# One transformer block with delta-rule mixer and seven-product feed-forward

A Trainium2 kernel in Tile, and a series of changes to it. Each change is traced through the code, then its result is given.

The kernel runs one modulated transformer block over 2048 prompt tokens and 32 sample tokens: RMS norms, a delta-rule and gating mixer, a squared-ReLU feed-forward and a final norm. The large matrix products use high and low F32R parts (`mm3`), and the feed-forward walks `NB` = 4 token batches, most of them with seven products on weight quadrants and stored sums of them instead of eight on the quadrants alone. Every instruction is first recorded by `Program.op` with the regions it reads and writes; predecessors come from those regions, and a scheduler then picks the order in which the recorded functions are issued. SBUF slots, slabs, PSUM banks and DRAM scratch tiles each sit behind a `Mem`, and rings such as `self.draw`, `self.dw` and `self.fbanks` hand out places in turn. An op on the pseudo-engine `NONE` names a whole slot or bank as its output when a new tile takes that place.

## The inputs

The reference program's inputs, by name, type and shape:

~~~text
x_prompt: float32 [1, 2048, 1024]
x_sample: float32 [1, 32, 1024]
c_prompt: float32 [1, 1024]
c_sample: float32 [1, 1024]
state_conv: float32 [1, 1, 3, 1536]
state_delta: float32 [1, 1, 4, 128, 128]
ada_w: float32 [1, 1024, 6144]
ada_b: float32 [1, 6144]
norm_mix_g: float32 [1, 1024]
norm_ffn_g: float32 [1, 1024]
w_in: float32 [1, 1024, 3080]
sgu_norm_g: float32 [1, 512]
sgu_w: float32 [1, 4, 128, 128]
sgu_b: float32 [1, 4, 128]
conv_w: float32 [1, 4, 1536]
dt_bias: float32 [1, 4]
a_log: float32 [1, 4]
dn_norm_g: float32 [1, 128]
w_out: float32 [1, 1024, 1024]
w_up: float32 [1, 1024, 4096]
w_down: float32 [1, 4096, 1024]
final_norm_g: float32 [1024]
~~~

## The kernel

This version passes the check below. Parts that the changes do not touch are left out, as marked.

~~~python
import heapq
import numpy as np
import concourse.bass as bass
import concourse.tile as tile
from concourse import mybir
F32 = mybir.dt.float32
F32R = mybir.dt.float32r
AF = mybir.ActivationFunctionType
ALU = mybir.AluOpType
ET = mybir.EngineType
PSUM = bass.MemoryType.PSUM
DRAM = bass.MemoryType.DRAM
P = 128
D = 1024
KT = 8
NP_ = 2048
NS = 32
T = NP_ + NS
H = 4
EPS = 1e-6
NEG = -1.0e30
GROUPS = [[(0, 512), (512, 512)], [(0, 400), (400, 400), (800, 256)]]
T0 = [0, 1024]
TW = [1024, 1056]
CHUNKS = [list(range(0, 8)), list(range(8, 17))]
WZ = 260
G = 260
NB = T // (2 * G)
SETTLE = 6
SLABW = 8 * WZ
NC_ = 17
SLOT = 1056
HALF = 528
NSLOT = 28
PE, DVE, ACT, POOL, DMA, NONE = range(6)
TABLES = {AF.Silu: "silu", AF.Gelu_apprx_tanh: "gelu", AF.Exp: "exp", AF.Ln: "ln"}
DMA_LATENCY = 3500
SPARE = 400
ROW_SPARE = 1200
LATENCY = {(PE, DVE): 230, (PE, ACT): 230, (PE, POOL): 230, (DVE, PE): 380, (DVE, DVE): 130, (DVE, ACT): 160,
           (DVE, POOL): 190, (DVE, DMA): 150, (ACT, PE): 370, (ACT, DVE): 175, (ACT, ACT): 180, (ACT, POOL): 210,
           (ACT, DMA): 150, (POOL, PE): 390, (POOL, DVE): 100, (POOL, ACT): 130, (POOL, POOL): 130, (POOL, DMA): 100}
PORT = 100
CHAIN, INV, LOCAL, EVAC, GEMM, IDLE = range(6)
ORDER = [list(range(10)), [0, 2, 3, 4, 5, 6, 7, 1, 8, 9]]
def segs(hf, g):
    o, w = GROUPS[hf][g]
    if hf == 1 and g == 2:
        return [(0, w - NS, 0), (w - NS, NS, 1)]
    return [(0, w, 0)]
class Mem:
    def __init__(self, n, p=P, whole=False):
        self.arr = np.empty((n, p), np.uint8)
        self.reads, self.writes = [], []
        self.all = Region(self.arr) if whole else None
    def view(self, lo, shape, real):
        n = int(np.prod(shape[1:]))
        a = self.arr[lo : lo + n].reshape(tuple(shape[1:]) + (self.arr.shape[1],))
        a = np.moveaxis(a, -1, 0)[: shape[0]]
        return View(self, a, a, real, ())
    def read(self, reg, i, preds):
        preds.update(j for r, j in self.writes if r.meets(reg))
        self.reads.append((reg, i))
# ... lines 64 to 80 left out
    def covers(self, o):
        return self.dense and self.lo <= o.lo and o.hi <= self.hi
    def meets(self, o):
        if self.lo >= o.hi or o.lo >= self.hi:
            return False
        return (self.dense and o.dense) or np.shares_memory(self.a, o.a)
class View:
    def __init__(self, mem, reg, sh, real, steps):
        self.mem, self.reg, self.sh, self.real, self.steps = mem, reg, sh, real, steps
    @property
    def region(self):
        return self.mem.all or Region(self.reg)
    @property
    def whole(self):
        return self.mem.all is not None
    @property
    def shape(self):
        return self.sh.shape
    @property
    def n(self):
        return int(np.prod(self.sh.shape[1:]))
    def step(self, name, sh, reg, *a, **k):
        return View(self.mem, reg, sh, self.real, self.steps + ((name, a, k),))
    def __getitem__(self, ix):
        sh = self.sh[ix]
        return self.step("__getitem__", sh, sh if self.reg is self.sh else self.reg, ix)
    def re(self, pat, **k):
# ... lines 108 to 128 left out
        return self.step("rearrange", np.broadcast_to(np.uint8(0), shape), self.reg, pat, **k)
    def bc(self, shape):
        return self.step("broadcast_to", np.broadcast_to(np.uint8(0), shape), self.reg, list(shape))
    def pbc(self, n):
        return self.step("partition_broadcast", np.broadcast_to(np.uint8(0), (n,) + self.shape), self.reg, n)
    def f32(self):
        return self.step("bitcast", self.sh, self.reg, F32)
    @property
    def ap(self):
        x = self.real()
        for name, a, k in self.steps:
            x = getattr(x, name)(*a, **k)
        return x
def R(x):
    return x.ap if isinstance(x, View) else x
class Op:
    __slots__ = ("eng", "cost", "lat", "fn", "npred", "succ", "prio", "table", "port", "ready", "start", "spare")
    def __init__(self, eng, cost, lat, fn, prio, table):
        self.eng, self.cost, self.lat, self.fn, self.prio, self.table = eng, cost, lat, fn, prio, table
        self.npred, self.succ, self.ready, self.start = 0, [], 0.0, 0.0
        self.spare = SPARE if eng == PE and prio == GEMM else 0.0
class Program:
    def __init__(self):
        self.ops = []
        self.prio = EVAC
    def at(self, prio):
        prog = self
        class At:
            def __enter__(self):
                self.old, prog.prio = prog.prio, prio
            def __exit__(self, *a):
                prog.prio = self.old
        return At()
    def op(self, eng, cost, fn, outs, ins, lat=0.0, table=None, after=()):
        i = len(self.ops)
        preds = set(after)
        for v in ins:
            if isinstance(v, View):
                v.mem.read(v.region, i, preds)
        for v in outs:
            if isinstance(v, View):
                v.mem.write(v.region, i, preds)
        preds.discard(i)
        o = Op(eng, cost, lat, fn, self.prio, table)
        views = [v for v in list(outs) + list(ins) if isinstance(v, View)]
        o.port = len(views) > len(outs) and (eng == POOL or eng == DVE and not any(v.whole for v in views))
        o.npred = len(preds)
        for j in preds:
            self.ops[j].succ.append(i)
        self.ops.append(o)
        return i
    def schedule(self):
# ... lines 181 to 191 left out
        def release(i, t):
# ... lines 193 to 195 left out
            else:
                heapq.heappush(wait[o.eng], (t, i))
        def finish(i, start, end):
            o = ops[i]
            o.start = start
# ... lines 201 to 215 left out
        while True:
            best = None
            for e in range(5):
# ... lines 219 to 224 left out
                if wait[e]:
                    at, i = wait[e][0]
                    at = max(free[e], at, shared if ops[i].port else 0.0)
                    t = at if t is None else min(t, at)
# ... lines 229 to 258 left out
class Kern:
    def __init__(self, tc, i, o):
        self.tc, self.nc, self.i, self.o = tc, tc.nc, i, o
        self.p = Program()
    def act(self, out, in_, func, scale=None, bias=None, accum=None):
        nc = self.nc
        c = (52 if in_.whole else 94) + 0.833 * out.n
        kw = {}
        for name, v in (("scale", scale), ("bias", bias), ("accum_out", accum)):
            if v is not None:
                kw[name] = v
                c += 93 if isinstance(v, View) else 0
        self.p.op(ACT, c, lambda: nc.scalar.activation(out=R(out), in_=R(in_), func=func, **{k: R(v) for k, v in kw.items()}),
                  [out, accum], [in_, scale, bias], table=TABLES.get(func))
    def _e(self, eng):
        return self.nc.gpsimd if eng == POOL else self.nc.vector
    def tt(self, out, a, b, op, eng=DVE):
        n = out.n
        if eng == DVE:
            c = 68 + 1.042 * n
        elif op == ALU.pow:
            c = 300 + 165 * n
        else:
            c = 150 + (1.65 if op == ALU.mult and n < 300 else 2.1 if n < 400 else 2.35) * n
        e = self._e(eng)
        self.p.op(eng, c, lambda: e.tensor_tensor(out=R(out), in0=R(a), in1=R(b), op=op), [out], [a, b])
    def stt(self, out, a, s, b, op0, op1):
        nc = self.nc
        c = 68 + 1.042 * out.n + (62 if isinstance(s, View) else 0)
        self.p.op(DVE, c, lambda: nc.vector.scalar_tensor_tensor(out=R(out), in0=R(a), scalar=R(s), in1=R(b), op0=op0, op1=op1),
                  [out], [a, s, b])
    def ts(self, out, a, s1, op0, s2=None, op1=None, eng=DVE):
        kw = {} if op1 is None else {"op1": op1}
        c = 68 + (1.042 if a.whole else 0.521) * out.n + 62 * sum(isinstance(s, View) for s in (s1, s2))
        if eng == POOL:
            c = 150 + 1.5 * out.n
        e = self._e(eng)
        self.p.op(eng, c, lambda: e.tensor_scalar(out=R(out), in0=R(a), scalar1=R(s1), scalar2=R(s2), op0=op0, **kw),
                  [out], [a, s1, s2])
# ... lines 298 to 304 left out
    def fill(self, out, value, eng=POOL):
        e = self._e(eng)
        self.p.op(eng, 100 + out.n, lambda: e.memset(R(out), value), [out], [])
    def transpose32(self, out, in_):
        nc = self.nc
        self.p.op(DVE, 68 + 1.042 * out.n, lambda: nc.vector.transpose(R(out), R(in_)), [out], [in_])
    def dma(self, out, in_, n=None):
        nc = self.nc
        v = out if isinstance(out, View) else in_
        b = 4 * int(np.prod(v.shape)) if n is None else n
        x = b / 360
        self.p.op(DMA, max(500, x), lambda: nc.sync.dma_start(out=R(out), in_=R(in_)), [out], [in_], lat=DMA_LATENCY + min(0, x - 500))
    def mms(self, calls, cost):
        nc = self.nc
        def fn():
            for out, l, r, kw in calls:
                nc.tensor.matmul(R(out), R(l), R(r), **kw)
        shape = (calls[0][1].shape[0], calls[0][1].n)
        self.p.op(PE, cost, fn, [c[0] for c in calls], [x for c in calls for x in c[1:3]], table=shape)
    def mm(self, out, lhsT, rhs, cost=None, start=True, stop=True, **kw):
        c = cost or 9 + 4 * rhs.n / 2.4
        self.mms([(out, lhsT, rhs, dict(start=start, stop=stop, **kw))], c)
    def tr(self, out, in_, ident):
        nc = self.nc
        self.p.op(PE, 114, lambda: nc.tensor.transpose(R(out), R(in_), R(ident)), [out], [in_, ident])
    def mm3(self, ps, wh, wl, ah, al, first, last, **kw):
        self.mms([(ps, wh, ah, dict(start=first, stop=False, **kw)), (ps, wh, al, dict(start=False, stop=False, **kw)),
                  (ps, wl, ah, dict(start=False, stop=last, **kw))], 3 * (0.443 * ps.n + 5))
    def sbuf(self, name, shape, dtype=F32):
        t = self.per.tile(list(shape), dtype, name=name)
        return Mem(int(np.prod(shape[1:]))).view(0, shape, lambda: t)
    def dram(self, name, shape, dtype=F32):
        t = self.dr.tile(list(shape), dtype, name=name)
        return Mem(int(np.prod(shape[1:])), shape[0]).view(0, shape, lambda: t)
    def slot(self, s, lo, shape):
        n = int(np.prod(shape[1:]))
        assert lo + n <= SLOT, (s, lo, shape)
        box = self.slots[s]
        def real():
            x = box["t"][: shape[0], lo : lo + n]
            if len(shape) == 3:
                x = x.rearrange("p (a b) -> p a b", a=shape[1])
            if len(shape) == 4:
                x = x.rearrange("p (a b c) -> p a b c", a=shape[1], b=shape[2])
            return x
        return box["m"].view(lo, shape, real)
    def era(self, s, dtype):
        box = self.slots[s]
        def fn():
            box["t"] = self.slp.tile([P, SLOT], dtype, tag=f"s{s}", name=f"s{s}")
        self.p.op(NONE, 0.0, fn, [box["m"].view(0, (P, SLOT), None)], [])
    def bank(self, tag):
        ring = self.banks[tag]
        b = ring.pop(0)
        ring.append(b)
        cell = {}
        def fn():
            cell["t"] = self.psp.tile([P, 512], F32, tag=f"b{b}", name=f"{tag}{b}")
        v = self.bmem[b].view(0, (P, 512), lambda: cell["t"])
        self.p.op(NONE, 0.0, fn, [v], [])
        return v
    def ring(self, tag, places, shape):
        self.rings[tag] = [(s, lo) for s, lo in places]
        self.rshape[tag] = shape
    def new(self, tag, shape=None):
        r = self.rings[tag]
        s, lo = r.pop(0)
        r.append((s, lo))
        return self.slot(s, lo, shape or self.rshape[tag])
    def half(self, tag, w=512):
        return self.new(tag, (P, w))
    def slab(self, src, n):
# ... lines 377 to 379 left out
        def fn():
            cell["h"] = self.slabs.tile([P, SLABW], F32R, tag=f"wh{k}", name="wh")
            cell["l"] = self.slabs.tile([P, SLABW], F32R, tag=f"wl{k}", name="wl")
# ... lines 383 to 404 left out
    def next_slab(self):
        cur = self.sn
        self.sn = self.slab(*self.sq.pop(0)) if self.sq else None
        return cur
    def run(self):
        tc, nc = self.tc, self.nc
        engines = {ET.PE, ET.DVE, ET.Activation, ET.Pool, ET.SP}
        with (
            tc.tile_pool(name="per", bufs=1) as self.per,
            tc.tile_pool(name="slabs", bufs=1, reuse_waits="tile") as self.slabs,
            tc.tile_pool(name="slots", bufs=1, reuse_waits="tile") as self.slp,
            tc.tile_pool(name="dram", bufs=1, space=DRAM) as self.dr,
            tc.tile_pool(name="ps", bufs=1, space=PSUM) as self.psp,
# ... lines 418 to 425 left out
    def setup(self):
# ... lines 427 to 471 left out
        rg("vn", [(13, 512), (13, 640)], (P, P))
        sl = self.slot
        self.S = [sl(13, 768, (P, P)), sl(13, 896, (P, P)), sl(14, 0, (P, P)), sl(14, 128, (P, P))]
        self.Ss = sl(14, 256, (P, P))
        self.triu = sl(14, 384, (P, P))
        self.mask = sl(14, 512, (P, P))
        for n, ring in enumerate(("sml", "smc", "smv")):
            rg(ring, [(14, 640 + 48 * n + 16 * e) for e in range(3)], (P, 16))
        self.wsT = sl(15, 0, (P, H, P))
# ... lines 481 to 483 left out
        def small(name, shape, s=16):
            v = sl(s, pos[0], shape)
            pos[0] += v.n
            setattr(self, name, v)
# ... lines 488 to 501 left out
        rg("yo", hv(20), (P, 512))
        self.row = sl(24, 0, (P, SLOT))
        rg("ada", [(s, 0) for s in range(4)], (P, 1024))
        self.raws += [sl(6, 0, (P, SLABW // 2))]
        rg("adr", [(0, 0), (1, 0), (2, 0), (7, 0)], (P, 1024))
        self.arow = sl(13, 0, (P, 512))
        dt = self.dram
        self.kq_d = [dt(f"kq_d{h}", [P, 2, T]) for h in range(H)]
        self.v_d = [dt(f"v_d{h}", [P, T]) for h in range(H)]
        self.z_d = [dt(f"z_d{h}", [P, T]) for h in range(H)]
        self.gc_d = [dt(f"gc_d{f}", [H * 9, P]) for f in range(2)]
        self.pk_d = [[dt(f"pk_d{h}_{b}", [P, 3, 256]) for b in range(9)] for h in range(H)]
        self.us_d = [[dt(f"us_d{h}_{f}", [P, 1024 + NS]) for f in range(2)] for h in range(H)]
        self.h1_d = [dt(f"h1_d{k}", [P, TW[1]]) for k in range(KT)]
        self.nd_d = [[dt(f"nd_d{h}_{f}", [64 + 2 * f, 256]) for f in range(2)] for h in range(H)]
        self.ud_d = [dt(f"ud_d{e}", [9, 4, 1024]) for e in range(2)]
        self.nud = 0
        self.s_d = dt("s_d", [P, H, T])
        self.mix_d = [[dt(f"mix_d{f}_{k}", [P, TW[f]]) for k in range(KT)] for f in range(2)]
        self.x2_d = [dt(f"x2_d{k}", [P, T]) for k in range(KT)]
        self.r2_d = dt("r2_d", [P, T])
        self.th_d = [[dt(f"th_d{e}_{i}", [P, 4, G]) for i in range(7)] for e in range(2)]
        self.su_d = [[[dt(f"su_d{s}_{i}{e}", [P, 512]) for e in range(2)] for i in range(4)] for s in range(16)]
        self.sd_d = [[dt(f"sd_d{u}_{i}", [P, 512]) for i in range(4)] for u in range(16)]
        self.ssq = [None, None]
    def startup(self):
        i, c = self.i, self.dma
        c(self.craw, i["cT"])
        self.act(self.cs, self.craw, AF.Silu)
        self.fill(self.ones, 1.0, DVE)
        self.fill(self.mhalf, -0.5, DVE)
        xr = [[8, 9, 10, 11], [4, 5, 7, 12]]
        x = [[self.slot(s, lo, (P, 512)) for s in xr[g] for lo in (0, HALF)] for g in range(2)]
        load = lambda g: [c(x[g][k], self.x_src(0)(k, 512 * g, 512)) for k in range(KT)]
        row = [self.row[:, 512 * g : 512 * g + 512] for g in range(2)]
        def stats(g):
            acc = row[g]
            self.act(acc, x[g][0], AF.Square)
            for k in range(1, KT):
                sq = self.half("E")
                self.act(sq, x[g][k], AF.Square)
                self.tt(acc, acc, sq, ALU.add, DVE if g == 0 or k % 2 else POOL)
            self.rms_row([acc], 512, acc)
        load(0)
        k1 = self.slot(13, 512, (P, 248))
        c(k1, i["k1"])
        self.adab = k1[:, :96].re("p (j k q) -> p j k q", j=6, k=KT)
        self.cp(self.nrm, k1[:, 96:120].re("p (n k) -> p n k", n=3))
        self.cp(self.ident, k1[:, 120:248])
        stats(0)
        self.sq = self.slab_list()
        self.sn = self.slab(*self.sq.pop(0))
        z = [self.next_slab(), self.sn]
        ps = [self.bank("C") for _ in range(2)]
        for e in range(2):
            self.fill(ps[e], 0.0, DVE)
        zs = [self.bank(t) for t in "gggL"]
        for k in range(KT):
            self.ada_first(k, ps[k % 2])
            self.h_tile(0, 0, k, x[0][k], row[0], self.a1, 0)
            for h in range(H):
                self.gemm_k(zs[h][:, :512], *z[h // 2], h % 2, 0, 0, k)
        for h in range(H):
            self.z_out(0, 0, h, zs[h])
        load(1)
        stats(1)
        for k in range(KT):
            self.h_tile(0, 1, k, x[1][k], row[1], self.a1, 0)
        self.next_slab()
        self.consts()
    def consts(self):
        i = self.i
        ld = lambda v, src: self.dma(v, src, 4 * int(np.prod(v.shape)))
        bc = lambda v, n: self.dma(v, i[n].partition_broadcast(P))
        with self.p.at(GEMM):
            ld(self.wsT, i["wsT"])
            self.fill(self.wsT[64:128, :, 0:64], 0.0)
            bc(self.sgub, "sgub")
            bc(self.sgug, "sgug")
            ld(self.triu, i["triu"])
            ld(self.mask, i["mask"])
            ld(self.convw, i["convw"])
            ld(self.sconv, i["sconv"])
            ld(self.dngc, i["dngc"])
            bc(self.dtb, "dtb")
            bc(self.alog, "alog")
            for h in range(H):
                self.fill(self.S[h], 0.0)
            self.fill(self.halo, 0.0)
            self.fill(self.ab, 0.0)
            zero = self.slot(4, 0, (P, 1024))[:36]
            self.fill(zero, 0.0)
            for d in self.ud_d:
                self.dma(d.re("c a x -> (c a) x"), zero)
            self.fill(self.z0, 0.0)
    def ada_first(self, f, ps):
        ws = []
        for e in range(2):
            w = self.new("ada")
            self.dma(w, self.i["ada0"][f, :, 1024 * e : 1024 * e + 1024])
            ws.append(w)
        for e in range(2):
            self.mms([(ps[32 * s : 32 * s + 2, :256], self.cs[:, 4 * e + s, :], ws[e][:, 256 * s : 256 * s + 256],
                       dict(start=(e == 0), stop=(e == 1), tile_position=(0, 32 * s), skip_group_check=True))
                      for s in range(4)], 480)
        ar = self.arow[:, 256 * (f % 2) : 256 * (f % 2) + 256]
        self.act(ar, ps[:, :256], AF.Copy)
        for e in range(2):
            self.tr(ps[:, 256 + 128 * e : 384 + 128 * e], ar[:, 128 * e : 128 * e + 128], self.ident)
        m = self.modc[:, 0:2, f]
        for s in range(4):
            part = ps[:, 256:512].re("p (e s r) -> p e s r", e=2, s=4)[:, :, s, 0:2]
            self.tt(m, part, self.adab[:, 0:2, f] if s == 0 else m, ALU.add)
        self.ts(self.a1[:, f], m[:, 1], 1.0, ALU.add, self.nrm[:, 0, f : f + 1], ALU.mult)
    def ada(self, j, tag, bank):
        ps = self.bank(bank)
        self.fill(ps, 0.0, DVE)
        for k2 in range(0, KT, 2):
            calls = []
            for k in (k2, k2 + 1):
                ws = []
                for e in range(2):
                    w = self.new(tag)
                    self.dma(w, self.i["adaw"][j - 1, k, :, 1024 * e : 1024 * e + 1024])
                    ws.append(w)
                calls += [(ps[32 * s : 32 * s + 2, :], self.cs[:, k, :], ws[s // 2][:, 512 * (s % 2) : 512 * (s % 2) + 512],
                           dict(start=(k == 0), stop=(k == KT - 1), tile_position=(0, 32 * s), skip_group_check=True))
                          for s in range(4)]
            self.mms(calls, 1750)
        self.act(self.arow, ps, AF.Copy)
        pt = self.bank(bank)
        for b in range(4):
            self.tr(pt[:, 128 * b : 128 * b + 128], self.arow[:, 128 * b : 128 * b + 128], self.ident)
        sel = pt.re("p (b s r) -> p b s r", b=4, s=4)[:, :, :, 0:2]
        v = lambda t: t[:, 2 * j : 2 * j + 2].re("p e (f b) q -> p b (e f) q", f=2)
        for b in range(4):
            self.tt(v(self.modc)[:, b], sel[:, b], v(self.adab)[:, b], ALU.add)
    def scale_col(self, out, kind, n):
        for q in range(2):
            self.stt(out[:, :, q], self.modc[:, kind, :, q], 1.0, self.nrm[:, n, :], ALU.add, ALU.mult)
    def rms_row(self, acc, w, out, spare=0.0):
        ps = self.bank("M")
        calls = []
        for e in range(0, w, P):
            n = min(P, w - e)
            for b, a in enumerate(acc):
                calls.append((ps[:n, e // P : e // P + 1], a[:, e : e + n], self.ones[:, 0:1],
                              dict(start=(b == 0), stop=(b == len(acc) - 1))))
        self.mms(calls, 100 + 110 * len(calls))
        self.p.ops[-1].spare = spare
        r = self.rcol[0]
        self.rcol.append(self.rcol.pop(0))
        full, rest = w // P, w % P
        parts = [(P, slice(0, full))] + ([(rest, slice(full, full + 1))] if rest else [])
        for n, c in parts:
            self.ts(r[:n, c], ps[:n, c], 1.0 / D, ALU.mult, EPS, ALU.add)
            self.tt(r[:n, c], r[:n, c], self.mhalf[:n, c], ALU.pow, POOL)
        pr = self.bank("M")
        for e in range(0, w, P):
            n = min(P, w - e)
            self.tr(pr[:, e : e + n], r[:n, e // P : e // P + 1].bc((n, P)), self.ident[:n, :n])
        if out is None:
            return pr[:, :w]
        self.act(out, pr[:, :w], AF.Copy)
        return out
    def rsqrt_small(self, r, m):
        p, n = m.shape
        self.tt(r, m, self.mhalf[:p, :n], ALU.pow, POOL)
    def x_src(self, hf):
        return lambda k, o, w: self.i["xT"][k, :, T0[hf] + o : T0[hf] + o + w]
    def x_stats(self, hf):
        for g, (o, w) in enumerate(GROUPS[hf]):
            acc = self.xacc[:, :w]
            for k in range(KT):
                x = self.half("E", w)
                self.dma(x, self.x_src(hf)(k, o, w))
                if k == 0:
                    self.act(acc, x, AF.Square)
                else:
                    self.act(x, x, AF.Square)
                    self.tt(acc, acc, x, ALU.add, POOL)
            self.rms_row([acc], w, acc, ROW_SPARE)
            for k in range(KT):
                x = self.half("E", w)
                self.dma(x, self.x_src(hf)(k, o, w))
                self.h_value(hf, g, k, x, acc, self.a1, 0)
                self.dma(self.h1_d[k][:, o : o + w], x)
    def h_tile(self, hf, g, k, x, r, a, kind):
# ... lines 690 to 693 left out
    def split(self, bh, bl, x, eng=DVE):
        self.act(bh, x, AF.Copy)
        self.tt(bl, x, bh.f32(), ALU.subtract, eng)
    def h_value(self, hf, g, k, x, r, a, kind):
        self.tt(x, x, r, ALU.mult, POOL if k % 3 == 2 else DVE)
        for so, sw, q in segs(hf, g):
            s = slice(so, so + sw)
            c, b = a[:, k, q : q + 1], self.modc[:, kind, k, q : q + 1]
            if k % 4 == 1 and not kind:
                self.ts(x[:, s], x[:, s], c, ALU.mult, b, ALU.add, POOL)
            elif kind or k % 4 == 3:
                self.act(x[:, s], x[:, s], AF.Identity, scale=c, bias=b)
            else:
                self.ts(x[:, s], x[:, s], c, ALU.mult, b, ALU.add)
    def h_group(self, hf, g, src, r, a, kind):
        o, w = GROUPS[hf][g]
# ... lines 710 to 720 left out
    def mixers(self):
        for hf in range(2):
            self.v_stage(hf)
            with self.p.at(CHAIN):
                self.gates(hf)
            fm = ["k0", "q0", "v0", "k1", "q1", "v1", "k2", "q2", "v2", "k3", "q3", "v3"]
# ... lines 727 to 759 left out
    def chunk(self, c):
        return (c * P, P) if c < 16 else (NP_, NS)
# ... lines 762 to 906 left out
    def batches(self, hf):
        return [(b, [2 * b, 2 * b + 1]) for b in (range(0, 4) if hf == 0 else range(4, 8))] + ([(8, [16])] if hf else [])
# ... lines 909 to 914 left out
    def delta_local(self, hf, h, nb):
# ... lines 916 to 929 left out
        for b, cl in self.batches(hf):
            n = len(cl)
            t0, w = self.chunk(cl[0])
            W = n * w
# ... lines 934 to 978 left out
    def pk_parts(self, n, w):
        if n == 2:
            return [(slice(0, P), slice(0, 3), slice(0, 256))]
        return [(slice(0, w), slice(0, 1), slice(0, w)), (slice(0, w), slice(1, 3), slice(0, P))]
    def delta_inv(self, hf, h, nb):
# ... lines 984 to 986 left out
        M = nb[:, :1024].re("p (c i) -> p c i", c=8)
# ... lines 988 to 1071 left out
    def delta_chain(self, hf, h):
        c0 = CHUNKS[hf][0]
        nch = len(CHUNKS[hf])
        S = self.S[h]
        bat = self.batches(hf)
        def load(b, cl):
            n = len(cl)
            t0, w = self.chunk(cl[0])
            W = n * w
# ... lines 1081 to 1092 left out
        for bi in range(len(bat)):
# ... lines 1094 to 1096 left out
            if n == 1:
                self.dma(self.o["dp"][h], S)
                S = self.Ss
# ... lines 1100 to 1131 left out
    def delta_out(self, hf, h, cl, of, so, f, t1):
        n = len(cl)
        t0, w = self.chunk(cl[0])
        W = n * w
# ... lines 1136 to 1193 left out
    def fsegs(self, b, g):
        return [(0, G - NS, 0), (G - NS, NS, 1)] if (b, g) == (NB - 1, 1) else [(0, G, 0)]
# ... lines 1196 to 1232 left out
    def turn(self, ring):
        x = ring.pop(0)
        ring.append(x)
        return x
    def raw(self, ring, src):
        x = self.turn(ring)
        self.dma(x, src)
        return x
    def operand(self, ring, x):
        hi, lo = self.turn(ring)
        self.split(hi, lo, x)
        return hi, lo
    def up_weights(self, b, s):
# ... lines 1246 to 1252 left out
        def sum_(i, x):
            if b == 0:
                hl = self.operand(self.uw, x)
                for e in range(2):
                    self.dma(self.su_d[s][i][e], hl[e].f32())
            else:
                hl = self.turn(self.uw)
                for e in range(2):
                    self.dma(hl[e].f32(), self.su_d[s][i][e])
            out.append(hl)
        plain = lambda q, x: out.append(self.operand(self.uw, x if b == 0 else self.raw(self.uraw, quad(q))))
        if b:
            s1 = s2 = s3 = s4 = a11 = a12 = a22 = None
        plain(0, a11)
        sum_(1, s2)
        sum_(0, s1)
        if b == 0:
            s3 = self.turn(self.uraw) if len(self.uraw) > 6 else a11
            self.tt(s3, a11, a21, ALU.subtract, POOL)
        sum_(2, s3)
        if b == 0:
            s4 = s2
            self.tt(s4, a12, s2, ALU.subtract, POOL)
        sum_(3, s4)
        plain(1, a12)
        plain(3, a22)
        return out
    def down_weights(self, b, u):
        quad = lambda q: self.i["w_d"][u, q]
        if self.plain(b, u // 2):
            a = [self.raw(self.draw, quad(q)) for q in range(4)]
            out = [self.operand(self.dw, x) for x in a]
            if b == 0 and u % 2 == 0:
                a11, a12, a21, a22 = a
                for i, (o, x, y, op) in enumerate(((a22, a21, a22, ALU.add), (a21, a11, a21, ALU.subtract),
                                                   (a11, a22, a11, ALU.subtract), (a12, a12, a11, ALU.subtract))):
                    self.tt(o, x, y, op, POOL)
                    self.dma(self.sd_d[u][(0, 2, 1, 3)[i]], o)
            return out
        return self.down_sums(b, u)
    def down_sums(self, b, u):
        quad = lambda q: self.i["w_d"][u, q]
        get = lambda x: self.raw(self.draw, x)
        sd = self.sd_d[u]
        if b == 1 and u % 2:
            a11, a12, a21, a22 = (get(quad(q)) for q in range(4))
            s1, s2 = (self.turn(self.draw) for _ in range(2))
            self.tt(s1, a21, a22, ALU.add, POOL)
            self.dma(sd[0], s1)
            self.tt(a21, a11, a21, ALU.subtract, POOL)
            self.dma(sd[2], a21)
            self.tt(s2, s1, a11, ALU.subtract, POOL)
            self.dma(sd[1], s2)
            for x in (a11, a21, s2, a12, s1, a22):
                yield self.operand(self.dw, x)
            self.tt(a12, a12, s2, ALU.subtract, POOL)
            self.dma(sd[3], a12)
            yield self.operand(self.dw, a12)
        else:
            for x in (quad(0), sd[2], sd[1], quad(1), sd[0], quad(3), sd[3]):
                yield self.operand(self.dw, get(x))
    def plain(self, b, q):
        return b == 0 or (b, q) == (NB - 1, 7)
    def feed_forward(self):
        sl = self.slot
        cell = {}
        def fn():
            for k in range(2):
                cell[k] = [self.slabs.tile([P, SLABW], F32R, tag=f"w{x}{k}", name=f"w{x}") for x in "hl"]
        view = lambda k, e: self.wmem[k][e].view(0, (P, SLABW), lambda: cell[k][e])
        wv = [[view(k, e) for e in range(2)] for k in range(2)]
        self.p.op(NONE, 0.0, fn, [v for w in wv for v in w], [])
        self.uw = [tuple(wv[k][e][:, 512 * j : 512 * j + 512] for e in range(2)) for k in (self.nslab % 2, (self.nslab + 1) % 2) for j in range(4)]
        for s in (3, 4, 5, 8, 9, 10, 11, 17, 18, 19, 20, 24, 27):
            self.era(s, F32R)
        at = lambda n: slice(G * (n // 7), G * (n // 7) + G)
        self.hp = [[(self.BH[n % 7][:, at(n)], self.BL[n % 7][:, at(n)]) for n in range(4 * i, 4 * i + 4)] for i in range(7)]
        piece = lambda v, e: v[:, G * e : G * e + G]
        pairs = [(self.BH[7], self.BL[7])] + [(sl(x, 0, (P, SLOT)), sl(y, 0, (P, SLOT))) for x, y in ((17, 18), (19, 20))]
        pairs = [(piece(x, e), piece(y, e)) for x, y in pairs for e in range(4)]
        pairs += [(piece(x, e), piece(x, e + 2)) for x in (sl(s, 0, (P, SLOT)) for s in (11, 24, 2)) for e in range(2)]
        self.rp8, self.rpa, self.rpb = pairs[:16], pairs[10:], pairs[:10]
        two = lambda s: [sl(s, 512 * e, (P, 512)) for e in range(2)]
        self.dw = [(x, y) for s, t in ((4, 5), (8, 9), (10, 3)) for x, y in zip(two(s), two(t))]
        self.uw.append(tuple(two(27)))
        self.uraw = two(0) + two(1) + two(2)
        self.draw = [self.raw1[0][:, 512 * e : 512 * e + 512] for e in range(2)] + two(21)
        self.acc = [[sl(12 + m // 2, G * (2 * (m % 2) + g), (P, G)) for g in range(2)] for m in range(KT)]
        self.fbanks = list(range(8))
        self.h2_load(0)
        def up(b, s, ops):
            self.ffn_up(b, s, self.up_weights(b, s), ops)
            if (b, s) == (0, 15):
                self.uraw = self.draw = self.draw + self.uraw[:4]
                self.era(2, F32R)
            if s == 8 and b < NB - 1:
                self.h2_values(b + 1)
            if s == 15 and b < NB - 1:
                self.h2_load(b + 1)
        for b in range(NB):
            ops = {}
            for e in range(2):
                up(b, e, ops)
            for q in range(8):
                if (b, q) == (NB - 1, 7):
                    self.dw += self.uw
                if q == SETTLE:
                    self.settle(b)
                then = {}
                for u, _ in enumerate(self.ffn_down8(b, q, ops) if self.plain(b, q) else self.ffn_down(b, q, ops)):
                    if q < 7 and u < 2:
                        up(b, 2 * q + 2 + u, then)
                ops = then
    def take(self):
        b = self.fbanks.pop(0)
        self.banks["f"] = [b]
        return b, self.bank("f")[:, :G]
    def give(self, *banks):
        self.fbanks += [b for b, _ in banks]
    def ffn_up(self, b, s, w, ops):
        e = s % 2
        def product(n, i, ps, start):
            for k in range(4):
                c = slice(128 * k, 128 * k + 128)
                with self.p.at(GEMM):
                    self.mm3(ps[1], w[n][0][:, c], w[n][1][:, c], *self.hp[i][k], start and k == 0, k == 3, skip_group_check=True)
        def place(m, g):
            if self.plain(b, s // 2):
                return self.new("fk")
            return self.new("fr") if e else self.keep[g][m]
        def finish(m, g, t, src=None):
            self.act(t, t if src is None else src, AF.Relu)
            self.act(t, t, AF.Square)
            self.hidden(b, s, m, g, t, ops)
        if s == 0:
            self.keep = [[self.new("fk") for _ in range(2)] for _ in range(2)]
        W = self.take()
# ... lines 1390 to 1392 left out
        Z = self.take()
# ... lines 1394 to 1397 left out
        X = self.take()
# ... lines 1399 to 1401 left out
        Y = self.take()
# ... lines 1403 to 1419 left out
    def hidden(self, b, s, m, g, t, ops):
        def put(name, x):
            ring = self.rp8 if b == 0 else self.rpb if s % 2 else self.rpa
            ops.setdefault(name, {})[m] = self.operand(ring, x)
# ... lines 1424 to 1459 left out
    def ffn_down(self, b, q, ops):
# ... lines 1461 to 1474 left out
        def first(u):
            B1.append([self.take() for _ in range(2)])
            product("B11", B1[u], True, w[u])
            add(B1[u], [2 * u, 2 * u + 1], 0, True)
        for u in range(2):
# ... lines 1480 to 1494 left out
            product("T1", B1[u], False, w[u])
            add(B1[u], hi, 1, last=True)
            product("T4", B2, False, w[u])
            add(B2, hi, 0, last=True)
            self.give(*B2)
            product("B22", B1[u], False, w[u])
            add(B1[u], lo, 1, True, True)
            self.give(*B1[u])
            yield
# ... lines 1504 to 1506 left out
    def ffn_down8(self, b, q, ops):
        w = {}
        for g, u in ((0, 0), (0, 1), (1, 0), (1, 1)) if b else ((0, 0), (1, 0), (0, 1), (1, 1)):
            if u not in w:
                w[u] = self.down_weights(b, 2 * q + u)
            for i in range(2):
                for j in range(2):
                    m = 4 * i + 2 * u + j
                    ps = self.take()
                    for e in range(2):
                        wh, wl = w[u][2 * i + e]
                        for k in range(2):
                            c = slice(256 * k + 128 * j, 256 * k + 128 * j + 128)
                            with self.p.at(GEMM):
                                self.mm3(ps[1], wh[:, c], wl[:, c], *ops[(e, g)][k], e == k == 0, e == k == 1)
                    self.add(b, q, m, g, ps[1], True)
                    self.give(ps)
                    if q == 7:
# ... lines 1525 to 1531 left out
    def square(self, b, m, g):
        end = (b, g) == (NB - 1, 1)
        a = self.acc[m][g]
        if self.ssq[g] is None or self.ssq[g][0] != b:
            sa = self.new("fs")
            self.ssq[g] = [b, sa]
            self.act(sa, a, AF.Square)
            return
        x = self.new("fp" if end and m == 7 else "fx")
        self.act(x, a, AF.Square)
        sa = self.ssq[g][1]
        if end and m in (6, 7):
            self.ssq[g].append(x)
        else:
            self.tt(sa, sa, x, ALU.add, DVE if end else POOL)
    def final(self, b, g, sq):
        t0 = 2 * G * b + G * g
        end = (b, g) == (NB - 1, 1)
        r = self.rms_row(sq, G, None if end else sq[0], 0.0 if end else ROW_SPARE)
        for m in range(KT):
            a, n = self.acc[m][g], self.nrm[:, 2, m : m + 1]
            with self.p.at(GEMM):
                if end:
                    if m % 2 == 0:
                        y = self.slot(6 + m // 4, 2 * G * (m // 2 % 2), (P, 2, G))
                    self.stt(y[:, m % 2], a, n, r, ALU.mult, ALU.mult)
                    if m % 2:
                        self.dma(self.o["yT"][m - 1 : m + 1, :, t0 : t0 + G].rearrange("m p t -> p m t"), y)
                    continue
                if m % 2 == 0 and (b < NB - 1 or m < 6):
                    self.tt(a, a, r, ALU.mult, POOL)
                    self.act(a, a, AF.Copy, scale=n)
                else:
                    self.stt(a, a, n, r, ALU.mult, ALU.mult)
                with self.p.at(LOCAL):
                    self.dma(self.o["yT"][m, :, t0 : t0 + G], a)
def layout(x_prompt, x_sample, c_prompt, c_sample, state_conv, state_delta, ada_w, ada_b, norm_mix_g, norm_ffn_g,
           w_in, sgu_norm_g, sgu_w, sgu_b, conv_w, dt_bias, a_log, dn_norm_g, w_out, w_up, w_down, final_norm_g):
    ac = np.ascontiguousarray
    a = {}
    a["xT"] = np.concatenate([x_prompt[0], x_sample[0]], 0).T.reshape(KT, P, T)
    a["cT"] = np.stack([c_prompt[0], c_sample[0]], -1).reshape(KT, P, 2).transpose(1, 0, 2)
    a["ada0"] = ada_w[0][:, :2048].reshape(KT, P, 2, KT, P).transpose(3, 1, 0, 2, 4).reshape(KT, P, 2048)
    a["adaw"] = ada_w[0][:, 2048:].reshape(KT, P, 2, 2048).transpose(2, 0, 1, 3)
    col = lambda v: v.reshape(-1, P).T
    norms = [col(g) for g in (norm_mix_g[0], norm_ffn_g[0], final_norm_g)]
    a["k1"] = np.concatenate([np.repeat(col(ada_b[0]), 2, 1)] + norms + [np.eye(P, dtype=np.float32)], 1)
    w = w_in[0]
    u, v, q, k, vv, z, ab = (w[:, s:e] for s, e in (
        (0, 512), (512, 1024), (1024, 1536), (1536, 2048), (2048, 2560), (2560, 3072), (3072, 3080)))
    lay = lambda m: m.reshape(KT, P, -1).transpose(1, 0, 2).reshape(P, -1)
    a["w_v"] = np.stack([lay(np.concatenate([v[:, 256 * s : 256 * s + 256], ab[:, 4 * s : 4 * s + 4]], 1)) for s in range(2)])
    hd = lambda m, h: m[:, 128 * h : 128 * h + 128]
    cols = [hd(z, h) for h in range(H)] + [hd(m, h) for h in range(H) for m in (k, q, vv)] + [hd(u, g) for g in range(4)]
    a["w_b"] = np.stack([lay(np.concatenate(cols[2 * s : 2 * s + 2], 1)) for s in range(10)])
    a["w_o"] = np.stack([lay(w_out[0][:, 256 * s : 256 * s + 256]) for s in range(4)])
    a["w_u"] = w_up[0].reshape(2, 4, P, 16, 2, P).transpose(3, 4, 0, 2, 1, 5).reshape(16, 4, P, 512)
    a["w_d"] = w_down[0].reshape(8, 2, 2, P, 2, 2, 2, P).transpose(0, 5, 4, 1, 3, 2, 6, 7).reshape(16, 4, P, 512)
    a["convw"] = conv_w[0].reshape(4, 12, P).transpose(2, 1, 0)
    a["sconv"] = state_conv[0, 0].reshape(3, 12, P).transpose(2, 1, 0)
    a["wsT"] = sgu_w[0].transpose(2, 0, 1)
    a["sgub"] = sgu_b[0].reshape(-1)
    a["sgug"] = sgu_norm_g[0]
    a["dngc"] = dn_norm_g[0].reshape(P, 1)
    a["dtb"] = dt_bias[0]
    a["alog"] = a_log[0]
    a["s0"] = state_delta[0, 0]
    a["triu"] = np.triu(np.ones((P, P), np.float32))
    a["mask"] = np.where(np.triu(np.ones((P, P), bool)), 0.0, NEG).astype(np.float32)
    a["eye16"] = np.eye(16, dtype=np.float32).reshape(-1)
    return {n: ac(t) for n, t in a.items()}
OUTS = {"yT": (KT, P, T), "conv": (2, P, 12, 3), "dp": (H, P, P), "ds": (H, P, P), "sv": (NS, 512)}
def unlayout(r):
    ac = np.ascontiguousarray
    y = r["yT"].reshape(D, T).T
    cv = [ac(r["conv"][q].transpose(2, 1, 0).reshape(1, 1, 3, 1536)) for q in range(2)]
    return (ac(y[:NP_])[None], ac(y[NP_:])[None], cv[0], r["dp"][None, None], cv[1], r["ds"][None, None], r["sv"][None, None])
def body(tc, **aps):
    ins = {n: a for n, a in aps.items() if n not in OUTS}
    Kern(tc, ins, {n: aps[n] for n in OUTS}).run()
def kernel(**inputs):
# ... lines 1613 to 1616 left out
    aps = {n: nc.dram_tensor(n, a.shape, mybir.dt.from_np(a.dtype), kind="ExternalInput").ap() for n, a in arrays.items()}
    aps.update({n: nc.dram_tensor(n, s, F32, kind="ExternalOutput").ap() for n, s in OUTS.items()})
    with tile.TileContext(nc) as tc:
        body(tc, **aps)
    r = run_bass_kernel_spmd(nc, [arrays], core_ids=[0])
    return unlayout({n: np.asarray(r.results[0][n]) for n in OUTS})
~~~

## The check

Each version is built for the chip and then run in the instruction-level simulator with its race detector on. The run must end, and the outputs must be finite and agree with the reference within bounds. A version can fail by a data race (a PSUM bank conflict among them), a semaphore race, a deadlock, NaN or inf, wrong values, a read of memory that it has not written, or a refusal by the build. The simulator fills memory that was never written with NaN and refuses most reads of bytes that still belong to an earlier tile. Tile gives a tile its slot at its first write; tiles of one tag take their slots in the order in which the code first writes them, while other ready work may be reordered; a deadlock over slots is found when the kernel is built.

## Change 1, to the kernel above

~~~diff
--- before.py
+++ after.py
@@ -1294,7 +1294,7 @@
         quad = lambda q: self.i["w_d"][u, q]
         get = lambda x: self.raw(self.draw, x)
         sd = self.sd_d[u]
-        if b == 1 and u % 2:
+        if b == 1 and u % 2 and u < 8:
             a11, a12, a21, a22 = (get(quad(q)) for q in range(4))
             s1, s2 = (self.turn(self.draw) for _ in range(2))
             self.tt(s1, a21, a22, ALU.add, POOL)
@@ -1316,12 +1316,12 @@
     def feed_forward(self):
         sl = self.slot
         cell = {}
-        def fn():
-            for k in range(2):
-                cell[k] = [self.slabs.tile([P, SLABW], F32R, tag=f"w{x}{k}", name=f"w{x}") for x in "hl"]
+        def fn(k):
+            cell[k] = [self.slabs.tile([P, SLABW], F32R, tag=f"w{x}{k}", name=f"w{x}") for x in "hl"]
         view = lambda k, e: self.wmem[k][e].view(0, (P, SLABW), lambda: cell[k][e])
         wv = [[view(k, e) for e in range(2)] for k in range(2)]
-        self.p.op(NONE, 0.0, fn, [v for w in wv for v in w], [])
+        for k in range(2):
+            self.p.op(NONE, 0.0, lambda k=k: fn(k), wv[k], [])
         self.uw = [tuple(wv[k][e][:, 512 * j : 512 * j + 512] for e in range(2)) for k in (self.nslab % 2, (self.nslab + 1) % 2) for j in range(4)]
         for s in (3, 4, 5, 8, 9, 10, 11, 17, 18, 19, 20, 24, 27):
             self.era(s, F32R)
~~~

The change has `down_sums` at `b == 1` read the stored sums for odd `u` from 9 up instead of forming them, and splits the `feed_forward` slab allocation into one op per `k`. Two things are to be checked: whether every `sd_d[u]` that is read has been written by then, and whether each `cell[k]` is set after its old slab's last use and before its views are used.

`sd_d[u]` has two writers. `down_weights` stores the four sums under `if b == 0 and u % 2 == 0:`, which covers 0, 2, ..., 14. `down_sums` stores them under `if b == 1 and u % 2 and u < 8:`, which now covers 1, 3, 5 and 7. No line writes the tiles of 9, 11, 13 and 15.

`NB` is 2080 // 520 = 4, so at `b == 1` `plain` is false for every `q`, and `down_weights(1, 9)` returns `down_sums(1, 9)`. The new condition is false there, and the `else` loop runs. Its first load is `quad(0)`, an input; its second is `get(sd[2])`, a DMA out of `sd_d[9][2]`. As `q` rises, 9 comes before 11, 13 and 15, so this is the first load from unwritten memory.

In the slab split, each op names both views of `wv[k]` as outputs, `k=k` fixes the index, and later uses of those views meet the same `wmem[k][e]`. That place holds. The load of `sd_d[9][2]` reads a tile made up of NaN.

Verdict: it produces NaN or inf.

Result: the version produced NaN or inf.

~~~text
NonfiniteError: sd_d9_2_379 has 65536 nan elements, 100%
~~~

## Change 2, to the kernel above

This one passes the check and is taken as given; a later change starts from it.

~~~diff
--- before.py
+++ after.py
@@ -664,6 +664,12 @@
             return pr[:, :w]
         self.act(out, pr[:, :w], AF.Copy)
         return out
+    def row_bank(self):
+        if self.fbanks is None:
+            return self.bank("M")
+        b, ps = self.take()
+        self.fbanks.append(b)
+        return ps
     def rsqrt_small(self, r, m):
         p, n = m.shape
         self.tt(r, m, self.mhalf[:p, :n], ALU.pow, POOL)
~~~

## Change 3, on top of change 2

~~~diff
--- before.py
+++ after.py
@@ -1288,7 +1288,7 @@
         if self.plain(b, u // 2):
             a = [self.raw(self.draw, quad(q)) for q in range(4)]
             out = [self.operand(self.dw, x) for x in a]
-            if b == 0 and u % 2 == 0:
+            if b == 0 and (u % 2 == 0 or u > 8):
                 a11, a12, a21, a22 = a
                 for i, (o, x, y, op) in enumerate(((a22, a21, a22, ALU.add), (a21, a11, a21, ALU.subtract),
                                                    (a11, a22, a11, ALU.subtract), (a12, a12, a11, ALU.subtract))):
~~~

The change makes `down_weights` at `b == 0` also form the four weight sums for odd `u` above 8 and store them in `sd_d[u]`. Two things are to be checked: whether the in-place POOL sums overwrite each `self.draw` buffer only after its `operand` split has read it, and whether the later `down_sums` writes and reads of the same `sd_d[u]` stay ordered and consistent.

Four calls of `raw` turn `self.draw`, which holds 4 buffers and later 8, so `a` is four distinct buffers. `operand` then records, for each one, the ACT copy and the subtraction that read it. Only afterwards does the loop record the sums; each names its buffer `o` as an output, so `op` collects predecessors for it through `v.mem.write`. Within the loop, `a21` takes `a11` before `a11` is replaced, and `a12` takes the replaced `a11`. All operands span the same 128 partitions, and the Trainium skill (GPSIMD Engine Reference) gives each Pool core its own 16, so no core reads another's share. The split reads first.

For u = 9, 11, 13 and 15 the stores go to indices 0, 2, 1, 3: a21+a22, a11-a21, a21+a22-a11, and a12 minus that third sum. At `b == 1`, `down_sums` forms the same four expressions from `quad` and stores them at the same indices. It reads no `sd` there. Reads begin at `b == 2`, and `Mem.read` makes every recorded write that meets the tile a predecessor. Both rounds of stores carry the same sums.

Verdict: it passes the check.

Result: the version passed the check.

## Change 4, on top of change 3

~~~diff
--- before.py
+++ after.py
@@ -524,6 +524,7 @@
         self.su_d = [[[dt(f"su_d{s}_{i}{e}", [P, 512]) for e in range(2)] for i in range(4)] for s in range(16)]
         self.sd_d = [[dt(f"sd_d{u}_{i}", [P, 512]) for i in range(4)] for u in range(16)]
         self.ssq = [None, None]
+        self.fbanks = None
     def startup(self):
         i, c = self.i, self.dma
         c(self.craw, i["cT"])
@@ -640,26 +641,23 @@
         for q in range(2):
             self.stt(out[:, :, q], self.modc[:, kind, :, q], 1.0, self.nrm[:, n, :], ALU.add, ALU.mult)
     def rms_row(self, acc, w, out, spare=0.0):
-        ps = self.bank("M")
-        calls = []
-        for e in range(0, w, P):
-            n = min(P, w - e)
-            for b, a in enumerate(acc):
-                calls.append((ps[:n, e // P : e // P + 1], a[:, e : e + n], self.ones[:, 0:1],
-                              dict(start=(b == 0), stop=(b == len(acc) - 1))))
-        self.mms(calls, 100 + 110 * len(calls))
-        self.p.ops[-1].spare = spare
+        at = list(range(0, w - P + 1, P))
+        if w % P:
+            at.append(w - P)
+        ps = self.row_bank()
+        for b, a in enumerate(acc):
+            calls = [(ps[:, j : j + 1], a[:, e : e + P], self.ones[:, 0:1], dict(start=(b == 0 and j == 0), stop=(b == len(acc) - 1), skip_group_check=True))
+                     for j, e in enumerate(at)]
+            self.mms(calls, 100 + 110 * len(calls))
+            self.p.ops[-1].spare = spare
         r = self.rcol[0]
         self.rcol.append(self.rcol.pop(0))
-        full, rest = w // P, w % P
-        parts = [(P, slice(0, full))] + ([(rest, slice(full, full + 1))] if rest else [])
-        for n, c in parts:
-            self.ts(r[:n, c], ps[:n, c], 1.0 / D, ALU.mult, EPS, ALU.add)
-            self.tt(r[:n, c], r[:n, c], self.mhalf[:n, c], ALU.pow, POOL)
-        pr = self.bank("M")
-        for e in range(0, w, P):
-            n = min(P, w - e)
-            self.tr(pr[:, e : e + n], r[:n, e // P : e // P + 1].bc((n, P)), self.ident[:n, :n])
+        n = len(at)
+        self.ts(r[:, :n], ps[:, :n], 1.0 / D, ALU.mult, EPS, ALU.add)
+        self.tt(r[:, :n], r[:, :n], self.mhalf[:, :n], ALU.pow, POOL)
+        pr = self.row_bank()
+        for j, e in enumerate(at):
+            self.tr(pr[:, e : e + P], r[:, j : j + 1].bc((P, P)), self.ident)
         if out is None:
             return pr[:, :w]
         self.act(out, pr[:, :w], AF.Copy)
@@ -1300,7 +1298,7 @@
         quad = lambda q: self.i["w_d"][u, q]
         get = lambda x: self.raw(self.draw, x)
         sd = self.sd_d[u]
-        if b == 1 and u % 2:
+        if b == 1 and u % 2 and u < 8:
             a11, a12, a21, a22 = (get(quad(q)) for q in range(4))
             s1, s2 = (self.turn(self.draw) for _ in range(2))
             self.tt(s1, a21, a22, ALU.add, POOL)
@@ -1322,12 +1320,12 @@
     def feed_forward(self):
         sl = self.slot
         cell = {}
-        def fn():
-            for k in range(2):
-                cell[k] = [self.slabs.tile([P, SLABW], F32R, tag=f"w{x}{k}", name=f"w{x}") for x in "hl"]
+        def fn(k):
+            cell[k] = [self.slabs.tile([P, SLABW], F32R, tag=f"w{x}{k}", name=f"w{x}") for x in "hl"]
         view = lambda k, e: self.wmem[k][e].view(0, (P, SLABW), lambda: cell[k][e])
         wv = [[view(k, e) for e in range(2)] for k in range(2)]
-        self.p.op(NONE, 0.0, fn, [v for w in wv for v in w], [])
+        for k in range(2):
+            self.p.op(NONE, 0.0, lambda k=k: fn(k), wv[k], [])
         self.uw = [tuple(wv[k][e][:, 512 * j : 512 * j + 512] for e in range(2)) for k in (self.nslab % 2, (self.nslab + 1) % 2) for j in range(4)]
         for s in (3, 4, 5, 8, 9, 10, 11, 17, 18, 19, 20, 24, 27):
             self.era(s, F32R)
@@ -1554,16 +1552,11 @@
         t0 = 2 * G * b + G * g
         end = (b, g) == (NB - 1, 1)
         r = self.rms_row(sq, G, None if end else sq[0], 0.0 if end else ROW_SPARE)
+        if end:
+            return self.final_end(t0, r)
         for m in range(KT):
             a, n = self.acc[m][g], self.nrm[:, 2, m : m + 1]
             with self.p.at(GEMM):
-                if end:
-                    if m % 2 == 0:
-                        y = self.slot(6 + m // 4, 2 * G * (m // 2 % 2), (P, 2, G))
-                    self.stt(y[:, m % 2], a, n, r, ALU.mult, ALU.mult)
-                    if m % 2:
-                        self.dma(self.o["yT"][m - 1 : m + 1, :, t0 : t0 + G].rearrange("m p t -> p m t"), y)
-                    continue
                 if m % 2 == 0 and (b < NB - 1 or m < 6):
                     self.tt(a, a, r, ALU.mult, POOL)
                     self.act(a, a, AF.Copy, scale=n)
@@ -1571,6 +1564,21 @@
                     self.stt(a, a, n, r, ALU.mult, ALU.mult)
                 with self.p.at(LOCAL):
                     self.dma(self.o["yT"][m, :, t0 : t0 + G], a)
+    def final_end(self, t0, r):
+        y = [self.slot(6 + m // 2, 2 * G * (m % 2), (P, 2, G)) for m in range(4)]
+        put = lambda m: self.dma(self.o["yT"][2 * m : 2 * m + 2, :, t0 : t0 + G].rearrange("m p t -> p m t"), y[m])
+        row = self.new("fr")
+        with self.p.at(GEMM):
+            for m in range(KT):
+                self.act(y[m // 2][:, m % 2], self.acc[m][1], AF.Copy, scale=self.nrm[:, 2, m : m + 1])
+        self.act(row, r, AF.Copy)
+        for m in (0, 1):
+            self.tt(y[0][:, m], y[0][:, m], row, ALU.mult, POOL)
+        for m in (1, 2, 3):
+            for e in range(2):
+                self.tt(y[m][:, e], y[m][:, e], r, ALU.mult)
+            put(m)
+        put(0)
 def layout(x_prompt, x_sample, c_prompt, c_sample, state_conv, state_delta, ada_w, ada_b, norm_mix_g, norm_ffn_g,
            w_in, sgu_norm_g, sgu_w, sgu_b, conv_w, dt_bias, a_log, dn_norm_g, w_out, w_up, w_down, final_norm_g):
     ac = np.ascontiguousarray
~~~

The change reworks `rms_row` into full-width blocks on `row_bank` banks, adds `final_end`, reads stored sums for odd `u` above 8, and splits the slab allocation. Two things are to be checked: whether every `sd_d[u]` read has been written at `b == 0`, and whether each column of `ps` accumulates all of `acc` with `start` set only at `b == 0 and j == 0`.

At `b == 0` the version it starts from already stores `sd_d[u]` for even `u` and for 9, 11, 13 and 15. The `else` loop of `down_sums` at `b == 1` therefore reads only those twelve. For 1, 3, 5 and 7 the first branch stores the sums at `b == 1`, and the `else` loop first reads them at `b == 2`. Every stored sum has a writer ahead of its reader.

For `w` = 260, `at` is [0, 128, 132], and each matmul writes 128 partitions of one column. The Trainium skill (PSUM — Partial Sum Buffer) states that a starting matmul clears the written bits of its whole bank on the quadrants it writes, and that a later one overwrites where the bit is clear and adds where it is set. The only start is the very first matmul. Columns 1 and 2 then overwrite at `b` = 0, and all three add afterwards.

Blocks 1 and 2 overlap on tokens 132 to 255 and hold equal sums there. `row_bank` hands its bank back early, but `rms_row` and `final_end` record their accesses before a later `take` can reach it, and `bank` names the whole bank as an output. In `final_end`, POOL multiplies by `row`, an SBUF copy, while DVE takes `r` as its single PSUM input; the four `put` calls cover all eight `m`.

Verdict: it passes the check.

Result: the version passed the check.

## Change 5, on top of change 3

~~~diff
--- before.py
+++ after.py
@@ -524,6 +524,7 @@
         self.su_d = [[[dt(f"su_d{s}_{i}{e}", [P, 512]) for e in range(2)] for i in range(4)] for s in range(16)]
         self.sd_d = [[dt(f"sd_d{u}_{i}", [P, 512]) for i in range(4)] for u in range(16)]
         self.ssq = [None, None]
+        self.fbanks = None
     def startup(self):
         i, c = self.i, self.dma
         c(self.craw, i["cT"])
@@ -640,26 +641,23 @@
         for q in range(2):
             self.stt(out[:, :, q], self.modc[:, kind, :, q], 1.0, self.nrm[:, n, :], ALU.add, ALU.mult)
     def rms_row(self, acc, w, out, spare=0.0):
-        ps = self.bank("M")
-        calls = []
-        for e in range(0, w, P):
-            n = min(P, w - e)
-            for b, a in enumerate(acc):
-                calls.append((ps[:n, e // P : e // P + 1], a[:, e : e + n], self.ones[:, 0:1],
-                              dict(start=(b == 0), stop=(b == len(acc) - 1))))
-        self.mms(calls, 100 + 110 * len(calls))
-        self.p.ops[-1].spare = spare
+        at = list(range(0, w - P + 1, P))
+        if w % P:
+            at.append(w - P)
+        ps = self.row_bank()
+        for b, a in enumerate(acc):
+            calls = [(ps[:, j : j + 1], a[:, e : e + P], self.ones[:, 0:1], dict(start=(b == 0), stop=(b == len(acc) - 1), skip_group_check=True))
+                     for j, e in enumerate(at)]
+            self.mms(calls, 100 + 110 * len(calls))
+            self.p.ops[-1].spare = spare
         r = self.rcol[0]
         self.rcol.append(self.rcol.pop(0))
-        full, rest = w // P, w % P
-        parts = [(P, slice(0, full))] + ([(rest, slice(full, full + 1))] if rest else [])
-        for n, c in parts:
-            self.ts(r[:n, c], ps[:n, c], 1.0 / D, ALU.mult, EPS, ALU.add)
-            self.tt(r[:n, c], r[:n, c], self.mhalf[:n, c], ALU.pow, POOL)
-        pr = self.bank("M")
-        for e in range(0, w, P):
-            n = min(P, w - e)
-            self.tr(pr[:, e : e + n], r[:n, e // P : e // P + 1].bc((n, P)), self.ident[:n, :n])
+        n = len(at)
+        self.ts(r[:, :n], ps[:, :n], 1.0 / D, ALU.mult, EPS, ALU.add)
+        self.tt(r[:, :n], r[:, :n], self.mhalf[:, :n], ALU.pow, POOL)
+        pr = self.row_bank()
+        for j, e in enumerate(at):
+            self.tr(pr[:, e : e + P], r[:, j : j + 1].bc((P, P)), self.ident)
         if out is None:
             return pr[:, :w]
         self.act(out, pr[:, :w], AF.Copy)
@@ -1300,7 +1298,7 @@
         quad = lambda q: self.i["w_d"][u, q]
         get = lambda x: self.raw(self.draw, x)
         sd = self.sd_d[u]
-        if b == 1 and u % 2:
+        if b == 1 and u % 2 and u < 8:
             a11, a12, a21, a22 = (get(quad(q)) for q in range(4))
             s1, s2 = (self.turn(self.draw) for _ in range(2))
             self.tt(s1, a21, a22, ALU.add, POOL)
@@ -1322,12 +1320,12 @@
     def feed_forward(self):
         sl = self.slot
         cell = {}
-        def fn():
-            for k in range(2):
-                cell[k] = [self.slabs.tile([P, SLABW], F32R, tag=f"w{x}{k}", name=f"w{x}") for x in "hl"]
+        def fn(k):
+            cell[k] = [self.slabs.tile([P, SLABW], F32R, tag=f"w{x}{k}", name=f"w{x}") for x in "hl"]
         view = lambda k, e: self.wmem[k][e].view(0, (P, SLABW), lambda: cell[k][e])
         wv = [[view(k, e) for e in range(2)] for k in range(2)]
-        self.p.op(NONE, 0.0, fn, [v for w in wv for v in w], [])
+        for k in range(2):
+            self.p.op(NONE, 0.0, lambda k=k: fn(k), wv[k], [])
         self.uw = [tuple(wv[k][e][:, 512 * j : 512 * j + 512] for e in range(2)) for k in (self.nslab % 2, (self.nslab + 1) % 2) for j in range(4)]
         for s in (3, 4, 5, 8, 9, 10, 11, 17, 18, 19, 20, 24, 27):
             self.era(s, F32R)
@@ -1554,16 +1552,11 @@
         t0 = 2 * G * b + G * g
         end = (b, g) == (NB - 1, 1)
         r = self.rms_row(sq, G, None if end else sq[0], 0.0 if end else ROW_SPARE)
+        if end:
+            return self.final_end(t0, r)
         for m in range(KT):
             a, n = self.acc[m][g], self.nrm[:, 2, m : m + 1]
             with self.p.at(GEMM):
-                if end:
-                    if m % 2 == 0:
-                        y = self.slot(6 + m // 4, 2 * G * (m // 2 % 2), (P, 2, G))
-                    self.stt(y[:, m % 2], a, n, r, ALU.mult, ALU.mult)
-                    if m % 2:
-                        self.dma(self.o["yT"][m - 1 : m + 1, :, t0 : t0 + G].rearrange("m p t -> p m t"), y)
-                    continue
                 if m % 2 == 0 and (b < NB - 1 or m < 6):
                     self.tt(a, a, r, ALU.mult, POOL)
                     self.act(a, a, AF.Copy, scale=n)
@@ -1571,6 +1564,21 @@
                     self.stt(a, a, n, r, ALU.mult, ALU.mult)
                 with self.p.at(LOCAL):
                     self.dma(self.o["yT"][m, :, t0 : t0 + G], a)
+    def final_end(self, t0, r):
+        y = [self.slot(6 + m // 2, 2 * G * (m % 2), (P, 2, G)) for m in range(4)]
+        put = lambda m: self.dma(self.o["yT"][2 * m : 2 * m + 2, :, t0 : t0 + G].rearrange("m p t -> p m t"), y[m])
+        row = self.new("fr")
+        with self.p.at(GEMM):
+            for m in range(KT):
+                self.act(y[m // 2][:, m % 2], self.acc[m][1], AF.Copy, scale=self.nrm[:, 2, m : m + 1])
+        self.act(row, r, AF.Copy)
+        for m in (0, 1):
+            self.tt(y[0][:, m], y[0][:, m], row, ALU.mult, POOL)
+        for m in (1, 2, 3):
+            for e in range(2):
+                self.tt(y[m][:, e], y[m][:, e], r, ALU.mult)
+            put(m)
+        put(0)
 def layout(x_prompt, x_sample, c_prompt, c_sample, state_conv, state_delta, ada_w, ada_b, norm_mix_g, norm_ffn_g,
            w_in, sgu_norm_g, sgu_w, sgu_b, conv_w, dt_bias, a_log, dn_norm_g, w_out, w_up, w_down, final_norm_g):
     ac = np.ascontiguousarray
~~~

The change reworks `rms_row` into full-width blocks on `row_bank` banks, adds `final_end`, reads stored sums for odd `u` above 8, and splits the slab allocation. Two things are to be checked: whether each column of `ps` keeps its partial sum across all of `acc` with `start=(b == 0)`, and whether a bank that `row_bank` returns to `self.fbanks` is retaken only after its last read.

In the last group `square` leaves three tiles in `self.ssq[g]`: `sa` with the squares of six feature blocks, and one `x` each for `m` 6 and 7. With `w` = 260, `at` is [0, 128, 132], so pass `b` = 0 issues three matmuls into one bank, all with `start=(b == 0)` true. The Trainium skill (PSUM — Partial Sum Buffer) states that each such start clears the written bits of the whole bank, leaving the data. After `j` = 2 only column 2 has its bits set. At `b` = 1, columns 0 and 1 are overwritten and column 2 adds; at `b` = 2 all three add. Columns 0 and 1 have lost `sa` and hold 256 of 1024 features.

`row_bank` returns a bank early, but `rms_row` and `final_end` record every access before another caller can take it, and `bank` names the whole bank as an output of its `NONE` op. That place holds.

The third transpose rewrites columns 132 to 259 from the intact column. The first 132 tokens, from `t0` = 1820, keep a mean square near a quarter of the true one, so the power of -0.5 doubles their outputs.

Verdict: it gives wrong values.

Result: the version gave wrong values.

~~~text
output 0 (1, 2048, 1024): relative error 2.499e-01 (under 2e-2 is asked for); farthest at (0, 1931, 612): 62.01252746582031 for 30.627609252929688
output 1 (1, 32, 1024): relative error 2.876e-06 (under 2e-2 is asked for); farthest at (0, 16, 67): -4.205312252044678 for -4.2053937911987305
output 2 (1, 1, 3, 1536): relative error 5.482e-07 (under 2e-2 is asked for); farthest at (0, 0, 0, 965): 1.4520015716552734 for 1.4519987106323242
output 3 (1, 1, 4, 128, 128): relative error 2.920e-06 (under 2e-2 is asked for); farthest at (0, 0, 3, 38, 67): 0.4544057548046112 for 0.45439958572387695
output 4 (1, 1, 3, 1536): relative error 5.896e-07 (under 2e-2 is asked for); farthest at (0, 0, 2, 240): -1.6069859266281128 for -1.6069823503494263
[cut]
~~~
